# A change to a kernel

A Trainium2 kernel in raw Bass. Each change is traced through the code before it is run; then its result is given, and at the end why.

## The inputs

From the reference program:

~~~python
D_MODEL = 1024
BATCH = 1
SEQ = 256
DEPTH = 2
N_MIXERS = 2
N_LAYERS_A = (DEPTH + 1) // 2
N_LAYERS_B = DEPTH // 2
FOX_HEADS = 16
FOX_HEAD_DIM = D_MODEL // FOX_HEADS
Q_BLOCK = 128
FOX_IN = 4 * D_MODEL + FOX_HEADS
RET_HEADS = 4
RET_QK_DIM = D_MODEL // RET_HEADS
RET_V_DIM = 2 * D_MODEL // RET_HEADS
RET_CHUNK = 128
RET_IN = 2 * RET_HEADS * RET_QK_DIM + 2 * RET_HEADS * RET_V_DIM
N_GROUPS = 4
EXPERTS_PER_GROUP = 8
N_EXPERTS = N_GROUPS * EXPERTS_PER_GROUP
TOP_K = 2
EXPERT_FF = D_MODEL // 2
MOE_BLOCK = 128
EPS = 1e-6
NEG_INF = -1e30
ROPE_BASE = 10000.0
F32 = jnp.float32
CTX_LEN = 256
GRID_W = 64
MLSTM_HEADS = 4
MLSTM_HEAD_DIM = D_MODEL // 8
MLSTM_WIDTH = MLSTM_HEADS * MLSTM_HEAD_DIM
MLSTM_CHUNK = 128
FORGET_BIAS = 4.0
SGU_GROUPS = 4
SGU_WIDTH = D_MODEL // 4
SGU_CHUNK = 128
CONV_WIDTH = D_MODEL // 4
CONV_K = 31
MIX_WIDTH = MLSTM_WIDTH + SGU_WIDTH + CONV_WIDTH
FFN_HIDDEN = int(math.ceil(8 * D_MODEL / 3 / 256)) * 256
Q_OFF = 0
def setup_inputs(seed=0):
    out = dict(first_inputs(seed))
    for name, value in second_inputs(seed + 1).items():
        if name != "x":
            out[name + "_2"] = value
    return out
def setup_inputs(seed=0):
    import zlib
    import numpy as np
    out = dict(_drawn_inputs(seed))
    spreads = {}
    factors = {'ret_gn_gain': 4.829,
     'norm_mix': 3.15,
     'router_group_b': 5.827,
     'router_expert_b': 5.181,
     'norm1_g_2': 5.398,
     'mlstm_g_2': 39.253,
     'sgu_ln_g_2': 8.0,
     'sgu_ln_b_2': 8.0,
     'sgu_b_2': 8.0,
     'conv_b_2': 8.0,
     'conv_ln_g_2': 50.571,
     'conv_ln_b_2': 42.326,
     'norm2_g_2': 6.537,
     'final_g_2': 8.921}
    for name, (base, spread) in spreads.items():
        noise = np.random.default_rng([zlib.crc32(name.encode()), seed]).standard_normal(out[name].shape)
        drawn = base * np.exp(spread * noise) if base else spread * noise
        out[name] = __import__('jax').numpy.asarray(drawn.astype(out[name].dtype))
    for name, factor in factors.items():
        out[name] = (out[name] * factor).astype(out[name].dtype)
    return out
~~~

## The kernel

This version passes the check below. Parts that the changes do not touch are left out, as marked.

~~~python
import contextlib
from contextlib import ExitStack
import numpy as np
import concourse.bass as bass
from concourse import mybir
F32 = mybir.dt.float32
I32 = mybir.dt.int32
F32R = mybir.dt.float32r
ALU = mybir.AluOpType
ACT = mybir.ActivationFunctionType
AX = mybir.AxisListType
MUL, ADD, SUB, MAX, MIN = ALU.mult, ALU.add, ALU.subtract, ALU.max, ALU.min
P = 128
DM = 1024
KC = DM // P
T = 256
EPS = 1e-6
NEG = -1e30
NE = 32
NX = 15
# ... lines 21 to 24 left out
SLOT = 2048
# ... lines 26 to 31 left out
VEC = {}
# ... lines 33 to 45 left out
NROW = 1024
RET_TAB = {"cos": (0, 256), "sin": (256, 256), "dec": (512, 1024)}
class Sig:
    def __init__(self, sem):
        self.sem, self.n, self.value, self.final = sem, 0, {}, False
    def up(self, key, by=1):
        self.n += by
        assert not self.final or self.value[key] == self.n, (key, self.n)
        assert self.final or key not in self.value, key
        self.value[key] = self.n
        return self.sem, by
    def at(self, key):
        return self.sem, (self.value[key] if self.final else 1)
class Turns:
    def __init__(self, items, kept):
        self.items, self.at, self.spot, self.past, self.gone = items, 0, {}, {}, {}
        self.now = [None] * len(items)
        self.held = set()
        kept.append(self)
    def rewind(self):
        self.at, self.now = 0, [None] * len(self.items)
    def next(self, key):
        while self.at in self.held:
            self.at = (self.at + 1) % len(self.items)
        i = self.at
        self.at = (i + 1) % len(self.items)
        self.past[key], self.now[i] = self.now[i], key
        self.spot[key] = i
        return self.items[i]
    def __getitem__(self, key):
        return self.items[self.spot.get(key, 0)]
    def hold(self, key):
        self.held.add(self.spot[key])
    def release(self, key):
        self.held.discard(self.spot[key])
    def free(self, key, *events):
        self.gone.setdefault(key, [])
        self.gone[key] += [v for v in events if v not in self.gone[key]]
    def freed(self, key):
        return self.gone.get(self.past[key], [])
class Dry:
    def __init__(self):
        self.If = self.Else = lambda *_: contextlib.nullcontext()
    def then_inc(self, *_):
        return self
# ... lines 91 to 97 left out
def bc(ap, shape, *axes):
    for x in axes:
        ap = ap.unsqueeze(x)
    return ap.to_broadcast(shape)
def build(nc, A):
    ctx = ExitStack()
    with ctx:
        kept, sigs, names = [], {}, [0]
        def sig(name):
            if name not in sigs:
                sigs[name] = Sig(ctx.enter_context(nc.semaphore(name)))
            return sigs[name]
        def space(stack, name, *dims, dt=F32, rows=P):
            names[0] += 1
            a = stack.enter_context(nc.sbuf_tensor(f"{name}_{names[0]}", [rows, int(np.prod(dims))], dt))[:, :]
            if len(dims) == 2:
                a = a.rearrange("p (a b) -> p a b", a=dims[0])
            if len(dims) == 3:
                a = a.rearrange("p (a b c) -> p a b c", a=dims[0], b=dims[1])
            if len(dims) == 4:
                a = a.rearrange("p (a b c d) -> p a b c d", a=dims[0], b=dims[1], c=dims[2])
            return a
# ... lines 120 to 126 stand in the diff
        base_slots = [space(ctx, f"ring{i}_", SLOT) for i in range(3)]
        x = xr[:, :, T:2 * T]
        banks = Turns([ctx.enter_context(nc.psum_tensor(f"bank{i}", [P, 512], F32)) for i in range(8)], kept)
        def V(name, a=0, n=None):
            o, wd = VEC[name]
            return vec[:, o + a:o + (wd if n is None else a + n)]
# ... lines 133 to 137 left out
        eps, ones, ident = V("eps"), V("ones"), V("ident")
# ... lines 139 to 148 left out
        mod_set, mod_mm, mod_row, mod_turn, mod_out = (sig(f"mod_{n}") for n in ("set", "mm", "row", "turn", "out"))
        diag_p = sig("diagonal")
        gm_v, gw_p = sig("mod_gain"), sig("norm_weight")
# ... lines 152 to 155 left out
        def events_wait(e, events):
            for s, k in events:
                e.wait_ge(*s.at(k))
# ... lines 159 to 167 left out
            def __init__(self, landed):
                self.landed, self.spot, self.past, self.gone = landed, {}, {}, {}
                self.rewind()
                kept.append(self)
# ... lines 172 to 187 left out
            def view(self, room, key, a, b):
                return room.slots[self.spot.get(key, 0)][:, 0:a * b].rearrange("p (a b) -> p a b", a=a)
            def free(self, key, *events):
                self.gone[key] = list(events)
            def ready(self, key):
                return self.landed[self.spot.get(key, 0)].at(key)
        ring = Ring(landed)
        class Lane:
            def __init__(self, room):
                self.slots, self.common, self.opened, self.seen, self.loads = [room("lane", SLOT) for _ in range(NLANE)], 0, room.opened, set(), 0
                self.ring = Ring(lane_landed)
                kept.append(self)
# ... lines 200 to 202 left out
            def __init__(self, bank):
                self.bank, self.now, self.past, self.spot, self.gone = bank, [], {}, {}, {}
                kept.append(self)
# ... lines 206 to 211 left out
            def next(self, key):
                self.group([key])
                return self[key]
# ... lines 215 to 220 left out
            def hold(self, key):
                pass
            release = hold
            def free(self, key, *events):
                self.gone[key] = list(events)
            def freed(self, key):
                return [v for k in self.past[key] for v in self.gone.get(k, [])]
            def ends(self):
                return [v for k in self.now for v in self.gone.get(k, [])]
        class Room:
            def __init__(self, name, slots, before, opened):
                self.stack = ctx.enter_context(ExitStack())
                self.name, self.opened, self.seen = name, opened, set()
                self.common = min(slots, len(before.slots), before.keeps) if before else slots
                self.keeps, self.ring, self.loads = NSLOT, ring, 0
                self.slots = base_slots + [self(f"ring{i}_", SLOT) for i in range(3, slots)]
                kept.append(self)
# ... lines 238 to 270 left out
            def loads(self, sp, a, b):
                for it in self.items[a:b]:
                    if it["i"] == 0:
                        self.ring.load(sp, it["load"], self.room,
                                  it["jb"]["W"][it["g"] * P:(it["g"] + it["kn"]) * P, it["o"]:it["o"] + it["n"]], it["kn"], it["n"])
            def sp(self, sp):
                self.loads(sp, 0, len(self.items))
# ... lines 278 to 299 left out
                    dve.tensor_tensor(low.bitcast(F32R), src, high, SUB).then_inc(*lo.up(it["key"]))
# ... lines 301 to 389 left out
            def act(self, act):
                ahead = len(self.pairs.items)
                for it in self.items:
                    self.act_high(act, it["at"] + ahead)
                    yield it
                    self.evict(act, "a", ev_a, it)
            def dve(self, dve):
                ahead = len(self.pairs.items)
                for it in self.items:
                    self.dve_low(dve, it["at"] + ahead)
                    yield it
                    self.evict(dve, "v", ev_v, it)
# ... lines 402 to 409 left out
            def __init__(self, name, xs, n, sq, rs, ready, early=False, bk=banks):
                self.bk = bk
                self.name, self.x, self.n, self.sq, self.rs, self.ready, self.early = name, xs, n, sq, rs, ready, early
# ... lines 413 to 484 left out
            def __init__(self, name, xs, n, sq, rs1, rs2, g, gw, ready):
                super().__init__(name, xs, n, sq, rs2, ready)
                self.rs1, self.g, self.gw = rs1, g, gw
# ... lines 488 to 522 left out
            def __init__(self, name, xs, n, scratch, ready):
                self.name, self.x, self.n, self.scratch, self.ready = name, xs, n, scratch, ready
            def act(self, act, c):
                events_wait(act, self.ready(c))
                if c >= 2:
                    act.wait_ge(*early_p.at((self.name, c - 2)))
                act.activation(self.scratch[c % 2], self.x[:, c, :], ACT.Square).then_inc(*early_a.up((self.name, c)))
# ... lines 530 to 542 left out
            def __init__(self, name, xs, n, scratch, ready, diag):
                super().__init__(name, xs, n, scratch, ready)
                self.diag = diag
            def act(self, act, c):
                events_wait(act, self.ready(c))
                act.activation(self.scratch[c], self.x[:, c, :], ACT.Square).then_inc(*early_a.up((self.name, c)))
# ... lines 549 to 593 left out
        def out_proj_act(act, g, early):
# ... lines 595 to 599 left out
                    early.act(act, c)
# ... lines 601 to 677 stand in the diff
                    events_wait(e, self.ready(c))
# ... lines 679 to 698 left out
        def fox():
# ... lines 700 to 703 left out
            W = A["fox_w_in"][0]
            xt, tmp, rs = room("xt", KC, T), room("tmp", KC, T), room("rs", T)
# ... lines 706 to 712 stand in the diff
            mx_b = Turns([rs[:, 8 * i:8 * i + 8] for i in range(4)], kept)
            ot = xt
            g = V("norm_mix")
            xin, cin = (z.rearrange("p a t -> p (a t)").rearrange("p (a d) -> p a d", a=2) for z in (qt, kt))
            gate_room = gt.rearrange("p a t -> p (a t)")
            rows, rows_h, rows_o = gate_room[:, 0:NROW], gate_room[:, NROW:2 * NROW], v[:, 0, :]
# ... lines 719 to 721 left out
            X = lambda k: (xh[:, k, :], xl[:, k, :])
# ... lines 723 to 726 left out
            proj = Gemm("fox_in", room, [
# ... lines 728 to 742 left out
            outp = Gemm("fox_out", room, [
# ... lines 744 to 747 left out
            def sp(sp):
                sp.dma_start(vec, A["vec"]).then_inc(*vec_in.up("vec", 16))
                sp.dma_start(xin, A["x"][0].rearrange("(a p) d -> p a d", p=P)).then_inc(*x_in.up("x", 16))
                proj.loads(sp, 0, 4)
# ... lines 752 to 759 stand in the diff
                pool.dma_start(wr, A["wr"][0]).then_inc(*wr_in.up(0, 16))
                pool.wait_ge(*v_step.at("wf_zero"))
# ... lines 762 to 767 stand in the diff
# ... lines 768 to 819 left out
            def pe(pe):
# ... lines 821 to 840 left out
                events_wait(pe, in_done)
# ... lines 842 to 847 left out
                n.then_inc(*cq_p.up("fox"))
                for i in range(N + 2):
                    if i < N:
                        scores_pe(pe, i)
                    if 1 <= i <= N:
# ... lines 853 to 860 stand in the diff
            def out_high(act, last):
                if not last:
                    outp.act_high(act, 2)
                act.wait_ge(*av_v.at(N - 1 if last else N - 3))
                for k in chunks(last):
                    act.activation(xh[:, k, :].bitcast(F32R), ot[:, k, :], ACT.Copy).then_inc(*o_h.up(("fox", k)))
            def act(act):
# ... lines 868 to 880 left out
                act.wait_ge(*row_in.at("row"))
                act.activation(rows_h.bitcast(F32R), rows, ACT.Copy).then_inc(*row_a.up("high"))
                for it in proj.act(act):
                    if it["at"] == q_end + 1:
                        act.wait_ge(*wf_in.at(64))
                        act.activation(wfh.bitcast(F32R), wf, ACT.Copy).then_inc(*fw_h.up("fox"))
                    if it["at"] == q_end + 4:
                        act.wait_ge(*cum_v.at("abs"))
                        act.activation(cum, cum, ACT.Exp, scale=-1.0).then_inc(*a_step.up("fox_exp"))
# ... lines 890 to 896 stand in the diff
# ... lines 897 to 901 left out
                    if 1 <= i <= N:
# ... lines 903 to 906 left out
                        act.activation(pt, banks[("turned", i - 1)][:, :], ACT.Copy).then_inc(*wt_a.up(i - 1))
# ... lines 908 to 915 stand in the diff
                    dve.wait_ge(*o_h.at(("fox", k)))
                    dve.tensor_tensor(xl[:, k, :].bitcast(F32R), ot[:, k, :], xh[:, k, :], SUB).then_inc(*o_l.up(("fox", k)))
            def dve(dve):
# ... lines 919 to 932 left out
                for it in proj.dve(dve):
                    if it["at"] == q_end + 1:
                        dve.wait_ge(*fw_h.at("fox"))
                        dve.tensor_tensor(wfl.bitcast(F32R), wf, wfh, SUB).then_inc(*fw_l.up("fox"))
                    if it["at"] == q_end + 4:
# ... lines 938 to 945 left out
                        dve.tensor_tensor_scan(cum, bc(ones[:, 0:1], [P, T]), ncum, 0.0, MUL, ADD).then_inc(*cum_v.up("cum"))
# ... lines 947 to 949 left out
                        for q0 in (0, 64):
# ... lines 951 to 957 stand in the diff
                banks.free("cq", (cq_v, "fox"))
                dve.wait_ge(*cq_v.at("fox"))
                for i in range(N + 2):
                    if 1 <= i <= N:
# ... lines 962 to 966 left out
                        dve.tensor_tensor(s, s, bc(m[:, 4:4 + nh], [P, nh, nk], 2), MUL).then_inc(*sc_w.up(i - 1))
                        mx_b.free(i - 1, (sc_w, i - 1))
                    if i < N:
# ... lines 970 to 981 left out
                        dve.tensor_reduce(m[:, 0:nh], s, AX.X, MAX).then_inc(*v_step.up(("max", i)))
# ... lines 983 to 987 left out
                    if i >= 2:
# ... lines 989 to 991 left out
                        dve.tensor_tensor(ot[q0:q0 + 64, c0:c0 + nh, qb * P:(qb + 1) * P],
# ... lines 993 to 1002 stand in the diff
# ... lines 1003 to 1047 left out
                def up(b, k):
                    ring.load(sp, quarter("up", b, k), room, Wu[b, k * 256:(k + 1) * 256, :], 2, DM)
# ... lines 1050 to 1197 left out
                dve.tensor_tensor(hs[0:64, :], hs[0:64, :], pq[K("up", b)][64:128, 0:256], MUL).then_inc(*up_v.up(K(b)))
# ... lines 1199 to 1604 left out
        def ret(before, opened, x_ready):
# ... lines 1606 to 1609 left out
            W = A["ret_w_in"][0]
            tmp, rs = room("tmp", KC, T), room("rs", T)
            qt, kt, v, gt = room("qt", 4, 2, T), room("kt", 4, 2, T), room("v", 2, 2048), room("gt", 16, T)
# ... lines 1613 to 1619 stand in the diff
            tab = room("tab", 1536)
            cos, sin, dec = (tab[:, o:o + w] for o, w in RET_TAB.values())
            dec = dec.rearrange("p (h t) -> p h t", h=4)
            X = lambda k: (xh[:, k, :], xl[:, k, :])
            norm = Norm("ret", x, T, tmp, rs, x_ready)
            norm.split_to(gt[:, 0:KC, :], xh, xl, [(0, T, lambda c: g[:, c:c + 1], None)])
            proj = Gemm("ret_in", room, [
# ... lines 1627 to 1633 left out
            outp = Gemm("ret_out", room, [
                job(A["ret_w_out"][0], 16, DM, lambda k: (gth[:, k, :], gtl[:, k, :]), T, lambda k: [(o_l, ("ret", k // 4))],
                    v=lambda e, j, o, n, ps: e.tensor_tensor(x[:, j, :], ps, x[:, j, :], ADD))], pairs)
            x_done = lambda c: [(ev_v, outp.out(0, 512 * (c // 4), c % 4))]
            early = Early("early1", x, T, [tmp[:, 0, :], tmp[:, 1, :]], x_done)
# ... lines 1639 to 1650 stand in the diff
                at = 0
# ... lines 1652 to 1662 left out
            def pe(pe):
                norm.sums(pe)
                run(proj.pe(pe))
                def scores(h):
# ... lines 1667 to 1697 left out
                def centre(h):
                    pe.wait_ge(*rv_a.at((h, 2)))
                    column_sum(("mean", h), [o_b[h][:, e, :] for e in range(4)]).then_inc(*rc_p.up(h))
                def var(h):
# ... lines 1702 to 1708 stand in the diff
                norm.squares(act, 0)
# ... lines 1710 to 1714 left out
                def values(h):
# ... lines 1716 to 1723 left out
                def centre(h):
# ... lines 1725 to 1728 left out
                def var(h):
                    hs = slice(4 * h, 4 * h + 4)
                    act.wait_ge(*rn_p.at(h))
                    act.activation(rs, banks[("var", h)][:, 0:T], ACT.Sqrt, bias=eps, scale=1.0 / 512).then_inc(*rn_a.up(h))
                    banks.free(("var", h), (rn_a, h))
# ... lines 1734 to 1741 stand in the diff
                norm.squares(dve, 1)
                norm.rstd(dve)
                norm.split_dve(dve, {2: lambda: proj.dve_low(dve, 1), 4: lambda: proj.dve_low(dve, 2)})
# ... lines 1745 to 1775 left out
                def var(h):
# ... lines 1777 to 1787 left out
# ... lines 1788 to 1796 stand in the diff
# ... lines 1797 to 1806 left out
        def take(pe, bk, key, whole=False):
# ... lines 1808 to 1811 left out
        def residual(L, g0, v):
            mod = mods[:, 128 * L:128 * L + 96].rearrange("p (c v) -> p c v", v=2)
# ... lines 1814 to 1828 left out
        def mixer(L, v, get, part, room, bk, opened, npairs, wide, rate, deep, early_in=None, x_ready=None, xx=None, rs=None):
            K = lambda *k: (L, v, *k)
            states_only = v == 0 and L == 1
# ... lines 1832 to 1837 left out
            cva, cvg, ut = tm[:, 0:2, :], tm[:, 2:4, :], tm[:, 4:6, :]
            sv = tf[:, 1536:2048].rearrange("p (a b) -> p a b", a=2)
            dts = [tf[:, 512 * i:512 * i + 512].rearrange("p (h t) -> p h t", h=4) for i in range(2)]
            if not states_only:
                lngb, wst, st6, mv, sr = get("lngb", 2, 256), get("wst", 4, P), get("st6", 2, 6), get("mv", 2, 2), get("sr", 2)
                qt, on = get("qt", 4, T), get("on", 2, 512)
            kt, vn = get("kt", 4, T), get("vn", 2, 4, 129)
# ... lines 1845 to 1850 stand in the diff
# ... lines 1851 to 1875 left out
            W = A["w_in_2"][L]
# ... lines 1877 to 1919 left out
            if not states_only:
                in_done += [(ln_a, K("silu", 1)), (sgu_v, K("gated", 1))]
                outp = Gemm(f"{name}_out", room, [
                    job(A["w_out_2"][L], KC, DM, X, T, lambda k: [(o_l, (name, k))], wide=wide, fill=xx[:, 0], back=bool(v), v=residual(L, 16, v))], pairs2,
                    opened=None if v else [(yt_a, K(1, 3))], bk=bk)
# ... lines 1925 to 1932 left out
            outs = [] if states_only else [0, 1, 2, 3]
            final = [2, 3] if v else []
# ... lines 1935 to 1940 stand in the diff
            def pool(pool):
# ... lines 1942 to 1947 stand in the diff
                    pool.dma_start(lngb[:, 1, :], A["sgu_ln_b_2"][L:L + 1, :].to_broadcast([P, 256])).then_inc(*sgu_in.up(K(1), 16))
                    pool.dma_start(wst, A["sgu_wt"][L]).then_inc(*sgu_in.up(K(2), 16))
            def gate_rows_pe(pe):
                pe.wait_ge(*ev_a.at(proj.out(0, 0, 0)))
# ... lines 1952 to 2016 left out
            def state_before(i):
# ... lines 2018 to 2023 stand in the diff
                    yield
                    yield from norm_turns(lambda part: None)
                for it in proj.pe(pe):
                    if it is None:
# ... lines 2028 to 2033 stand in the diff
# ... lines 2034 to 2043 left out
                events_wait(pe, in_done)
# ... lines 2045 to 2079 left out
                if v:
# ... lines 2081 to 2086 stand in the diff
                    for h in range(4):
                        n = pe.transpose(bank[:, h * P:(h + 1) * P], hn[:, a, h * P:(h + 1) * P], ident)
# ... lines 2089 to 2137 left out
            def act(act):
# ... lines 2139 to 2162 left out
                act.activation(bks, bk_, ACT.Copy, scale=128 ** -0.5).then_inc(*bks_a.up(K()))
                yield
                for it in proj.act_paced(act):
                    if it is None:
                        yield
                        continue
# ... lines 2169 to 2174 stand in the diff
                        if at == sgu_at:
# ... lines 2176 to 2183 left out
                events_wait(act, in_done)
# ... lines 2185 to 2244 left out
                def ready():
                    dve.wait_ge(*gate_v.at(K(n[0])))
# ... lines 2247 to 2450 left out
            def dve(dve):
                events_wait(dve, opened)
                norm.squares(dve, 1)
# ... lines 2454 to 2460 stand in the diff
                    dve.tensor_tensor(gg, gm[:, 0, :, v], norm.g, MUL).then_inc(*nrm.up((name, "gain")))
# ... lines 2462 to 2472 left out
                for it in proj.dve_paced(dve):
                    if it is None:
# ... lines 2475 to 2480 stand in the diff
                                chains, taps = None, iter(()) if states_only else conv(dve)
                            if chains is None and next(taps, True):
# ... lines 2483 to 2559 left out
        def ffn(L, v, room, lane, bk, opened, pairs, wide, x_ready, early_in=None, rs=None):
# ... lines 2561 to 2563 left out
            xx = room("xx", KC, 2, T)
# ... lines 2565 to 2570 stand in the diff
            st, get = room.part()
            hx = get("hx", 22, 2, T)
# ... lines 2573 to 2575 left out
            norm = Norm(early_in or name, xs, T, sq, rs, x_ready, early=bool(early_in), bk=bk)
            norm.split_to(tm, xh, xl, gains(L, 1, 24, v))
            X = lambda k: (xh[:, k, :], xl[:, k, :])
            Wu = A["w_gu_2"][L]
            def gate_out(e, c, ps):
                s = sg.next(K(c))
                for q, k in sg.freed(K(c)):
                    e.wait_ge(*q.at(k))
                return e.activation(s, ps, ACT.Silu)
# ... lines 2585 to 2603 left out
                early = LastEarly("last", xs, T, [last_sq[:, c, :] for c in range(KC)], x_done, diag)
# ... lines 2605 to 2611 stand in the diff
                yield
                yield
# ... lines 2614 to 2620 stand in the diff
                else:
                    yield from down.pe(pe)
# ... lines 2623 to 2635 left out
            def act(act):
# ... lines 2637 to 2649 left out
                for it in up.act_paced(act):
                    if it is None:
# ... lines 2652 to 2657 stand in the diff
                else:
                    yield from down.act_paced(act)
            def dve(dve):
                events_wait(dve, opened)
                norm.squares(dve, 1)
# ... lines 2663 to 2669 stand in the diff
                else:
# ... lines 2671 to 2673 left out
                for it in up.dve_paced(dve):
                    if it is None:
# ... lines 2676 to 2689 stand in the diff
            return dict(sp=s["loads"], pool=s["pool"], **{k: lambda e, f=s[k]: run(f(e)) for k in ("pe", "act", "dve")})
# ... lines 2691 to 2703 left out
        def context_ffn(room, lane, bk, rs):
            pairs = pair_buffers(room, 2)
            _, x_done, xx, first = ffn(0, 0, room, lane, bk, [], pairs, 256, lambda c: [], rs=rs)
# ... lines 2707 to 2729 left out
            def sp(sp):
                for a, s in enumerate((x_out_a, x_out)):
                    sp.wait_ge(*s.at(("out", a + 2)))
                    sp.dma_start(A["out"][0, a * P:(a + 1) * P, :], res[:, a, :]).then_inc(*out_in.up(("out", a), 16))
                sp.wait_ge(*out_in.at(("out", 1)))
            def pe(pe):
                for i in range(1, 4):
                    early.turn(pe, i)
# ... lines 2738 to 2762 left out
        room, early, x_done, s = fox()
        stages.append(s)
        room, x_done, s = moe(0, room, ended(x_done, early), early, x_done, context_mixer,
                              (("up", 1), ("up", 3), "across", ("down", 0)), (), NE - 2)
        stages.append(s)
        room, early, x_done, s = ret(room, x_done(0), x_done)
        stages.append(s)
        room, x_done, s = moe(1, room, ended(x_done, early), early, x_done, context_ffn,
                              (("up", 0), ("up", 1), ("up", 2), ("up", 3), "across", ("down", 0)), (("down", 1),), NE)
        stages.append(s)
        early, opened = None, x_done(0)
        for L in range(2):
# ... lines 2775 to 2812 left out
    for which in range(2):
# ... lines 2814 to 2831 left out
        "zero": np.zeros((P, 1)), "eps": np.full((P, 1), EPS), "eps2": np.full((P, 1), EPS * EPS), "jota": np.tile(np.arange(NX), (P, 1)),
# ... lines 2833 to 2861 left out
    o, _ = VEC["bg"]
    v[0:16, o:o + 2] = b[:, 2048:2064].T
    o, _ = VEC["bf"]
# ... lines 2865 to 2903 left out
~~~

## The check

Each version is built for the chip and then run in the instruction-level simulator with its race detector on. The run must end, and the outputs must be finite and agree with the reference within bounds. A version can fail by a data race, a semaphore race, a deadlock, NaN or inf, wrong values, a read of memory that it has not written, or a refusal by the build. The simulator fills memory that was never written with NaN and refuses most reads of bytes that still belong to an earlier tile.

## Change 1, to the kernel above

~~~diff
--- before.py
+++ after.py
@@ -120,7 +120,7 @@
         xr = space(ctx, "xr", KC, 2 * T)
         vec = space(ctx, "vec", NVEC)
         row, ones_r, pick = space(ctx, "row", NROW), space(ctx, "ones_r", 1), space(ctx, "pick", 16)
-        mods = space(ctx, "mods", 256)
+        mods, c_silu = space(ctx, "mods", 256), space(ctx, "c_silu", KC, 2)
         states, last_m = [space(ctx, "state", 2, 4, 129) for _ in range(2)], space(ctx, "last_m", 2)
         eid = space(ctx, "eid", 2 * NX + 2, dt=I32, rows=1)
         zeros, spare, wr = space(ctx, "zeros", 1), space(ctx, "spare", 96), space(ctx, "wr", KC, 36)
@@ -601,77 +601,90 @@
             for c in range(4, KC):
                 early.act(act, c)
         class Modulation:
-            def __init__(self, L, room):
-                self.L, self.room = L, room
-                self.cs, self.sel2 = room("cs", KC, 32), room("sel2", 2)
-                self.rows = Turns([room("mod_row", 512) for _ in range(2)], kept)
-                self.mod = mods[:, 128 * L:128 * L + 96].rearrange("p (c v) -> p c v", v=2)
-            def sp(self, sp, i):
-                for g in range(2):
-                    ring.load(sp, ("mod", self.L, i, g), self.room, A["w_mod_2"][self.L, g * 512:(g + 1) * 512, 512 * i:512 * i + 512], 4, 512)
-            def setup_dve(self, dve):
-                dve.memset(self.cs, 0.0).then_inc(*mod_set.up((self.L, 0)))
-                dve.tensor_reduce(self.sel2, ident.rearrange("p (a b) -> p b a", a=4)[:, 0:2, :], AX.X, ADD).then_inc(
-                    *mod_set.up((self.L, 1)))
-            def setup_act(self, act):
-                act.wait_ge(*mod_set.at((self.L, 0)))
-                act.activation(self.cs[:, :, 0], V("cc"), ACT.Silu)
-                act.activation(self.cs[:, :, 1], V("c"), ACT.Silu).then_inc(*mod_row.up((self.L, "set")))
-            def pe(self, pe, i):
-                L = self.L
-                if i == 0:
-                    pe.wait_ge(*mod_row.at((L, "set")))
-                if i < 12:
-                    key = ("mod", L, i)
+            def __init__(self, name, room, rounds, first=0, row=None):
+                self.name, self.room = name, room
+                self.units = [(L, r, k) for L, r in rounds for k in range(KC)][first:]
+                self.cs = room("cs", KC, 32)
+                self.rows = Turns([room("mod_row", 512) if row is None else row], kept)
+            def ends(self, i):
+                return [self.units[u][:2] for u in self.at(i) if self.units[u][2] == KC - 1] if i >= 0 else []
+            def at(self, i):
+                n = len(self.units)
+                return range(min(n, -(-n * i // 12)), min(n, -(-n * (i + 1) // 12)))
+            def sp(self, sp, units):
+                for L, r, k in units:
+                    ring.load(sp, ("mod", L, r, k), self.room, A["w_mod_2"][L, k * P:(k + 1) * P, SLOT * r:SLOT * (r + 1)], 1, SLOT)
+            def silu_act(self, act):
+                act.activation(c_silu[:, :, 0], V("cc"), ACT.Silu)
+                act.activation(c_silu[:, :, 1], V("c"), ACT.Silu).then_inc(*mod_row.up("silu"))
+            def setup_pool(self, pool):
+                pool.memset(self.cs, 0.0).then_inc(*mod_set.up((self.name, "zero")))
+                pool.wait_ge(*mod_set.at((self.name, "zero")))
+                pool.wait_ge(*mod_row.at("silu"))
+                pool.tensor_scalar(self.cs[:, :, 0:2], c_silu, 1.0, None, MUL).then_inc(*mod_set.up(self.name))
+            def unit_pe(self, pe, unit):
+                L, r, k = unit
+                key = ("mod", L, r)
+                pe.wait_ge(*mod_set.at(self.name))
+                if k == 0:
                     banks.next(key)
-                    for s, k in banks.freed(key):
-                        pe.wait_ge(*s.at(k))
-                    for g in range(2):
-                        w = ring.view(self.room, ("mod", L, i, g), 4, 512)
-                        pe.wait_ge(*ring.ready(("mod", L, i, g)))
-                        for c in range(4):
-                            n = pe.matmul(banks[key][32 * c:32 * c + 32, :], self.cs[:, 4 * g + c, :], w[:, c, :],
-                                          start=g == 0, stop=g == 1, tile_position=(0, 32 * c))
-                        n.then_inc(*mod_mm.up((L, i, g)))
-                        ring.free(("mod", L, i, g), (mod_mm, (L, i, g)))
-                if i:
-                    key = ("turn", L, i - 1)
-                    rr = self.rows[(L, i - 1)]
-                    banks.next(key)
-                    for s, k in banks.freed(key):
-                        pe.wait_ge(*s.at(k))
-                    pe.wait_ge(*mod_row.at((L, i - 1)))
-                    for j in range(4):
-                        n = pe.matmul(banks[key][:, 2 * j:2 * j + 2], rr[:, j * P:(j + 1) * P], self.sel2, start=True, stop=True)
-                    n.then_inc(*mod_turn.up((L, i - 1)))
-            def act(self, act, i):
-                if i == 12:
+                    banks.hold(key)
+                    for s, q in banks.freed(key):
+                        pe.wait_ge(*s.at(q))
+                w = ring.view(self.room, ("mod", L, r, k), 4, 512)
+                pe.wait_ge(*ring.ready(("mod", L, r, k)))
+                for j in range(4):
+                    n = pe.matmul(banks[key][32 * j:32 * j + 32, :], self.cs[:, k, :], w[:, j, :], start=k == 0, stop=k == KC - 1,
+                                  tile_position=(0, 32 * j))
+                n.then_inc(*mod_mm.up((L, r, k)))
+                ring.free(("mod", L, r, k), (mod_mm, (L, r, k)))
+                if k == KC - 1:
+                    banks.release(key)
+            def row_act(self, act, L, r):
+                row = self.rows.next((L, r))
+                act.wait_ge(*mod_mm.at((L, r, KC - 1)))
+                for s, q in self.rows.freed((L, r)):
+                    act.wait_ge(*s.at(q))
+                act.activation(row, banks[("mod", L, r)][:, :], ACT.Copy).then_inc(*mod_row.up((L, r)))
+                banks.free(("mod", L, r), (mod_row, (L, r)))
+            def turn_pe(self, pe, L, r):
+                key, row = ("turn", L, r), self.rows[(L, r)]
+                banks.next(key)
+                for s, q in banks.freed(key):
+                    pe.wait_ge(*s.at(q))
+                pe.wait_ge(*mod_row.at((L, r)))
+                used = ident.rearrange("p (a b) -> p a b", a=4)[:, :, 0:2]
+                for j in range(4):
+                    n = pe.matmul(banks[key][:, 8 * j:8 * j + 8], row[:, j * P:(j + 1) * P], used, start=True, stop=True)
+                n.then_inc(*mod_turn.up((L, r)))
+                self.rows.free((L, r), (mod_turn, (L, r)))
+            def out_dve(self, dve, L, r):
+                key = ("turn", L, r)
+                mod = mods[:, 128 * L:128 * L + 96].rearrange("p (c v) -> p c v", v=2)
+                gm = mods[:, 128 * L + 96:128 * L + 128].rearrange("p (i c v) -> p i c v", i=2, c=8)
+                dve.wait_ge(*mod_turn.at((L, r)))
+                dve.tensor_tensor(mod[:, 16 * r:16 * r + 16, :].rearrange("p (j c) v -> p j c v", j=4),
+                                  banks[key][:, 0:32].rearrange("p (c j v) -> p j c v", c=4, j=4),
+                                  bc(V("b_mod", 48 * L + 16 * r, 16).rearrange("p (j c) -> p j c", j=4), [P, 4, 4, 2], 3), ADD).then_inc(
+                    *mod_out.up((L, r)))
+                banks.free(key, (mod_out, (L, r)))
+                if r == 1:
                     return
-                key, L = ("mod", self.L, i), self.L
-                rr = self.rows.next((L, i))
-                act.wait_ge(*mod_mm.at((L, i, 1)))
-                if i >= 2:
-                    act.wait_ge(*mod_turn.at((L, i - 2)))
-                act.activation(rr, banks[key][:, :], ACT.Copy).then_inc(*mod_row.up((L, i)))
-                banks.free(key, (mod_row, (L, i)))
-            def gains_dve(self, dve):
-                L = self.L
-                gm = mods[:, 128 * L + 96:128 * L + 128].rearrange("p (i c v) -> p i c v", i=2, c=8)
-                dve.wait_ge(*mod_out.at((L, 11)))
-                for i, (nm, sc) in enumerate((("norm1", 8), ("norm2", 32))):
-                    n = dve.scalar_tensor_tensor(gm[:, i], self.mod[:, sc:sc + 8, :], 1.0, bc(V(nm, 8 * L, 8), [P, 8, 2], 2), ADD, MUL)
-                n.then_inc(*gm_v.up(L))
-            def dve(self, dve, i):
-                if not i:
-                    return
-                L, key = self.L, ("turn", self.L, i - 1)
-                if i == 1:
-                    dve.wait_ge(*mod_set.at((L, 1)))
-                b = bc(V("b_mod", 48 * L + 4 * (i - 1), 4), [P, 4, 2], 2)
-                dve.wait_ge(*mod_turn.at((L, i - 1)))
-                dve.tensor_tensor(self.mod[:, 4 * (i - 1):4 * i, :], banks[key][:, 0:8].rearrange("p (c v) -> p c v", v=2), b, ADD).then_inc(
-                    *mod_out.up((L, i - 1)))
-                banks.free(key, (mod_out, (L, i - 1)))
+                i, nm, sc = ((0, "norm1", 8), None, (1, "norm2", 32))[r]
+                dve.wait_ge(*mod_out.at((L, r)))
+                dve.scalar_tensor_tensor(gm[:, i], mod[:, sc:sc + 8, :], 1.0, bc(V(nm, 8 * L, 8), [P, 8, 2], 2), ADD, MUL).then_inc(
+                    *gm_v.up((L, i)))
+            def step_pe(self, pe, i):
+                for u in self.at(i):
+                    self.unit_pe(pe, self.units[u])
+                for L, r in self.ends(i - 1):
+                    self.turn_pe(pe, L, r)
+            def step_act(self, act, i):
+                for L, r in self.ends(i):
+                    self.row_act(act, L, r)
+            def step_dve(self, dve, i):
+                for L, r in self.ends(i - 1):
+                    self.out_dve(dve, L, r)
         class FirstNorm(Norm):
             def squares(self, e, which, half):
                 for c in (4 * half + which, 4 * half + which + 2):
@@ -706,7 +719,7 @@
             qt, kt, gt, v = room("qt", KC, T), room("kt", KC, T), room("gt", KC, T), room("v", 2, DM)
             cum, ncum, wf = room("cum", T), room("ncum", T), room("wf", KC, P)
             cum_s = room("cum_s", T)
-            mod = Modulation(0, room)
+            mod = Modulation("fox", room, [(0, 0), (0, 1)])
             s_b = Turns([tmp[:, 2 * i:2 * i + 2, :].rearrange("p a t -> p (a t)") for i in range(2)] + [room("scores", 2 * T)], kept)
             p_b = Turns([tmp[:, 4 + 2 * i:6 + 2 * i, :].rearrange("p a t -> p (a t)") for i in range(2)], kept)
             cq = rs[:, 64:96].rearrange("p (a h) -> p a h", a=2)
@@ -752,8 +765,7 @@
                 sp.dma_start(cin, A["ctx_2"][0].rearrange("(a p) d -> p a d", p=P)).then_inc(*ctx_in.up("ctx", 16))
                 sp.dma_start(rows, A["row"]).then_inc(*row_in.up("row", 16))
                 proj.loads(sp, 4, len(proj.items))
-                for i in range(12):
-                    mod.sp(sp, i)
+                mod.sp(sp, mod.units)
                 outp.sp(sp)
             def pool(pool):
                 pool.wait_ge(*x_in.at("x"))
@@ -762,6 +774,7 @@
                 for q0 in (0, 64):
                     pool.dma_start(wf[:, :, q0:q0 + H], W[:, 4 * DM:4 * DM + H].rearrange("(a p) n -> p a n", p=P)).then_inc(
                         *wf_in.up(q0, 16))
+                mod.setup_pool(pool)
             def scores_pe(pe, i):
                 qb, nh, nk, h0 = batches[i]
                 key = ("sc", i)
@@ -853,8 +866,7 @@
                         turned_pe(pe, i - 1)
                     if i >= 2:
                         values_pe(pe, i - 2)
-                    if i < 13:
-                        mod.pe(pe, i)
+                    mod.step_pe(pe, i)
                 out_proj_pe(pe, outp, early)
             def chunks(last):
                 return range(KC - 2, KC) if last else range(KC - 2)
@@ -890,7 +902,7 @@
                         act.wait_ge(*a_step.at("fox_exp"))
                         act.activation(cum, cum, ACT.Ln, bias=ones[:, 0:1]).then_inc(*a_step.up("fox_ln"))
                 events_wait(act, in_done)
-                mod.setup_act(act)
+                mod.silu_act(act)
                 for i in range(N + 2):
                     if i < N:
                         qb, nh, nk, h0 = batches[i]
@@ -908,8 +920,7 @@
                         banks.free(("turned", i - 1), (wt_a, i - 1))
                     if i >= N:
                         out_high(act, i - N)
-                    if i < 13:
-                        mod.act(act, i)
+                    mod.step_act(act, i)
                 out_proj_act(act, outp, early)
             def out_low(dve, chunks):
                 for k in chunks:
@@ -951,7 +962,6 @@
                             n = dve.tensor_tensor(cum_s[q0 + 32:q0 + 32 + H, :].bitcast(F32R), cum[q0:q0 + H, :], cum_s[q0:q0 + H, :], SUB)
                         n.then_inc(*cum_v.up("ncum"))
                 events_wait(dve, in_done)
-                mod.setup_dve(dve)
                 mask = vec[:, VEC["mask_z"][0]:VEC["mask_z"][0] + 2 * P]
                 dve.wait_ge(*cq_p.at("fox"))
                 dve.tensor_copy(cq, banks["cq"][:, 0:2 * H].rearrange("p (a h) -> p a h", a=2)).then_inc(*cq_v.up("fox"))
@@ -993,10 +1003,8 @@
                                           banks[("values", i - 2)][q0:q0 + 64, 0:nh * P].rearrange("p (a t) -> p a t", a=nh),
                                           gt[q0:q0 + 64, c0:c0 + nh, qb * P:(qb + 1) * P], MUL).then_inc(*av_v.up(i - 2))
                         banks.free(("values", i - 2), (av_v, i - 2))
-                    if i < 13:
-                        mod.dve(dve, i)
+                    mod.step_dve(dve, i)
                 out_low(dve, range(2, KC))
-                mod.gains_dve(dve)
                 run(outp.dve(dve))
             room.close()
             return room, early.name, x_done, dict(sp=sp, pe=pe, act=act, dve=dve, pool=pool)
@@ -1613,7 +1621,7 @@
             qf, kf = qt.rearrange("p h c t -> p (h c) t"), kt.rearrange("p h c t -> p (h c) t")
             t4 = tmp.rearrange("p (a h) t -> p a h t", a=2)
             sts = Turns([room("st", 384) for _ in range(2)], kept)
-            mod = Modulation(1, room)
+            mod = Modulation("ret", room, [(0, 2), (1, 0)])
             o_b = Turns([tmp[:, 0:4, :], room("o", 4, T)], kept)
             sq = tmp[:, 4:8, :]
             gn, g = V("gn"), V("norm_mix", 8, 8)
@@ -1639,12 +1647,12 @@
             in_done = [(ev_a, proj.out(3, 1536, 3)), (rot, ("k", 6))]
             def sp(sp):
                 proj.sp(sp)
-                for i in range(12):
-                    mod.sp(sp, i)
+                mod.sp(sp, mod.units)
                 outp.sp(sp)
             def pool(pool):
                 events_wait(pool, opened)
                 pool.dma_start(tab, A["ret_tab"]).then_inc(*tab_in.up("tab", 16))
+                mod.setup_pool(pool)
             def schedule(scores, values, centre, norm_, step):
                 scores(0)
                 values(0)
@@ -1702,7 +1710,7 @@
                     pe.wait_ge(*rc_a.at(h))
                     column_sum(("var", h), [sq[:, e, :] for e in range(4)]).then_inc(*rn_p.up(h))
                 events_wait(pe, in_done)
-                schedule(scores, values, centre, var, lambda i: mod.pe(pe, i))
+                schedule(scores, values, centre, var, lambda i: mod.step_pe(pe, i))
                 out_proj_pe(pe, outp, early)
             def act(act):
                 events_wait(act, opened)
@@ -1734,8 +1742,7 @@
                     act.wait_ge(*rn_v.at(h))
                     act.activation(gth[:, hs, :].bitcast(F32R), gt[:, hs, :], ACT.Copy).then_inc(*o_h.up(("ret", h)))
                 events_wait(act, in_done)
-                mod.setup_act(act)
-                schedule(lambda h: None, values, centre, var, lambda i: mod.act(act, i))
+                schedule(lambda h: None, values, centre, var, lambda i: mod.step_act(act, i))
                 out_proj_act(act, outp, early)
             def dve(dve):
                 events_wait(dve, opened)
@@ -1788,9 +1795,7 @@
                     dve.wait_ge(*o_h.at(("ret", h)))
                     dve.tensor_tensor(gtl[:, hs, :].bitcast(F32R), gt[:, hs, :], gth[:, hs, :], SUB).then_inc(*o_l.up(("ret", h)))
                 events_wait(dve, in_done)
-                mod.setup_dve(dve)
-                schedule(scores, lambda h: None, centre, var, lambda i: mod.dve(dve, i))
-                mod.gains_dve(dve)
+                schedule(scores, lambda h: None, centre, var, lambda i: mod.step_dve(dve, i))
                 run(outp.dve(dve))
             room.close()
             return room, early.name, x_done, dict(sp=sp, pe=pe, act=act, dve=dve, pool=pool)
@@ -1845,6 +1850,7 @@
             graw, g_in, g_f, bks = tm[:, 6, :], get("g_in", T), get("g_f", T), get("bks", 4)
             rB, rU, rM = get("gB", T), get("gU", T), get("gM", T)
             nw = get("nw", 2, 2, P)
+            mod = Modulation(name, get, [(1, 1), (1, 2)], row=ut.rearrange("p a t -> p (a t)")) if v and not L else None
             gg, g2 = (get("gain", KC) for _ in range(2)) if v and not L else (None, None)
             if states_only:
                 pairs, part2 = npairs, get
@@ -1935,6 +1941,17 @@
             def late():
                 return [] if states_only else [w for w in range(2) if ln_at + 2 * w > end]
             def loads(e):
+                if mod:
+                    mod.sp(e, mod.units[0:1])
+                    proj.loads(e, 0, 2)
+                    mod.sp(e, mod.units[1:2])
+                    proj.loads(e, 2, 4)
+                    mod.sp(e, mod.units[2:8])
+                    proj.loads(e, 4, len(proj.items))
+                    outp.loads(e, 0, 4)
+                    mod.sp(e, mod.units[8:12])
+                    outp.loads(e, 4, len(outp.items))
+                    return
                 proj.sp(e)
                 if not states_only:
                     outp.sp(e)
@@ -1942,6 +1959,8 @@
                 events_wait(pool, opened)
                 if v and not L:
                     norm.weights(pool)
+                if mod:
+                    mod.setup_pool(pool)
                 pool.memset(vn[:, :, :, 128:129], 1.0).then_inc(*vone.up(K()))
                 if not states_only:
                     pool.dma_start(lngb[:, 0, :], A["sgu_ln_g_2"][L:L + 1, :].to_broadcast([P, 256])).then_inc(*sgu_in.up(K(0), 16))
@@ -2018,6 +2037,9 @@
                 return K(i - 2, 1) if i >= 2 else (L, 0, i + 2, 1) if v else K("zero")
             def pe(pe):
                 norm.sums(pe)
+                if mod:
+                    for unit in mod.units[0:8]:
+                        mod.unit_pe(pe, unit)
                 yield
                 yield
                 if not v:
@@ -2028,6 +2050,8 @@
                         yield
                         continue
                     at = it["at"]
+                    if mod and at == ends["gate"] + 4:
+                        mod.turn_pe(pe, 1, 1)
                     if at == ends["gate"] + 2:
                         gate_rows_pe(pe)
                     if not states_only:
@@ -2081,6 +2105,9 @@
                     turns = out_proj_turns(pe, outp, early)
                     next(turns)
                     next(turns)
+                if mod:
+                    for unit in mod.units[8:12]:
+                        mod.unit_pe(pe, unit)
                 for a in range(2):
                     bank = take(pe, bk, K("yt", a), whole=True)
                     pe.wait_ge(*hn_v.at(K(a)))
@@ -2169,6 +2196,8 @@
                     at = it["at"]
                     if at == ends["gate"] + 2:
                         gate_rows_act(act)
+                        if mod:
+                            mod.row_act(act, 1, 1)
                     if at == ends["gate"] + 3:
                         gate_logs_act(act)
                     if not states_only:
@@ -2454,7 +2483,9 @@
                 if v:
                     proj.dve_low(dve, 2)
                 yield
-                dve.wait_ge(*gm_v.at(L))
+                dve.wait_ge(*gm_v.at((L, 0)))
+                if not states_only:
+                    dve.wait_ge(*mod_out.at((L, 1)))
                 settle = iter(())
                 if v and not L:
                     gm = mods[:, 96:128].rearrange("p (i c v) -> p i c v", i=2, c=8)
@@ -2475,6 +2506,8 @@
                         yield
                         continue
                     at = it["at"]
+                    if mod and at == ends["gate"] + 5:
+                        mod.out_dve(dve, 1, 1)
                     if at > ends["gate"] + 2:
                         for _ in range(rate):
                             if chains is not None and next(chains, True):
@@ -2565,6 +2598,7 @@
             diag, last_sq = (room("diag", KC, P), room("last_sq", KC, T)) if v and L else (None, None)
             rs = room("rs", T) if rs is None else rs
             sg = Turns([room("sg", T) for _ in range(2)], kept)
+            mod = Modulation(name, room, [(1, 2)], 4) if v and not L else None
             st, get = room.part()
             sq, tm = get("sq", KC, T), get("tm", KC, T)
             st.close()
@@ -2605,7 +2639,15 @@
             elif v:
                 early = Early(f"next{L}{v}", xs, T, sg.items, x_done)
             def loads(e):
-                up.sp(e)
+                if mod:
+                    mod.sp(e, mod.units[0:1])
+                    up.loads(e, 0, 2)
+                    mod.sp(e, mod.units[1:2])
+                    up.loads(e, 2, 4)
+                    mod.sp(e, mod.units[2:4])
+                    up.loads(e, 4, len(up.items))
+                else:
+                    up.sp(e)
                 down.sp(e)
             def pe(pe):
                 norm.sums(pe)
@@ -2614,7 +2656,12 @@
                 if not v:
                     yield
                     yield from norm_turns(lambda part: None)
-                for _ in up.pe(pe):
+                if mod:
+                    for unit in mod.units:
+                        mod.unit_pe(pe, unit)
+                for it in up.pe(pe):
+                    if mod and it and it["at"] == 3:
+                        mod.turn_pe(pe, 1, 2)
                     yield
                 if early:
                     out_proj_pe(pe, down, early)
@@ -2652,6 +2699,8 @@
                         yield
                         continue
                     hidden_parts(act, it, 0)
+                    if mod and it["at"] == 2:
+                        mod.row_act(act, 1, 2)
                     yield
                 if early:
                     out_proj_act(act, down, early)
@@ -2663,7 +2712,7 @@
                 if v:
                     up.dve_low(dve, 1)
                 yield
-                dve.wait_ge(*gm_v.at(L))
+                dve.wait_ge(*gm_v.at((L, 1)))
                 norm.rstd(dve)
                 if v:
                     norm.split_dve(dve, {4: lambda: up.dve_low(dve, 2)})
@@ -2676,14 +2725,19 @@
                         yield
                         continue
                     hidden_parts(dve, it, 1)
+                    if mod and it["at"] == 4:
+                        mod.out_dve(dve, 1, 2)
                     yield
                 if early:
                     run(down.dve(dve))
                 else:
                     yield from down.dve_paced(dve)
             def pool(pool):
+                if v:
+                    events_wait(pool, opened)
+                if mod:
+                    mod.setup_pool(pool)
                 if v and L:
-                    events_wait(pool, opened)
                     early.pool(pool)
             return early if v and L else early and early.name, x_done, xx, dict(loads=loads, pe=pe, act=act, dve=dve, pool=pool)
         def in_one_go(s):
~~~

### Trace

1. Hunks in diff order.
- Context: `c_silu` [P, 8, 2] is added beside `mods`.
- `Modulation` is rewritten. A unit is one 128-row, 2048-column slab; a round r is eight units summed in one bank. `cs` is filled by Pool, `sel2` is gone, and there is one row buffer.
- Fox: rounds (0,0),(0,1), `setup_pool`, `silu_act`, and `step_*` in place of `mod.pe/act/dve`; setup and gains are dropped.
- Ret: the same with (0,2),(1,0); `cs` is now set by Pool after `opened`.
- Mixer v=1, L=0: (1,1) and half of (1,2). The row buffer is `ut`, loads are interleaved, and there is a turn and an output in the projection.
- Mixer waits: `gm_v.at((L, 0))` and `mod_out.at((L, 1))`.
- Ffn v=1, L=0: units 4..7 of (1,2), row at item 2, turn at 3, output at 4. The wait becomes `gm_v.at((L, 1))`, and Pool waits on `opened`.

2. Arithmetic of a round. `w[:, j, :]` is columns 2048r+512j to +512. It meets `cs[:, k, :]`, whose columns 0:2 are the two conditions, and lands in partitions 32j, 32j+1. Rows k*128 match chunk k of `cs`, as the old 4g+c did. The load is [P,1,2048] and the view 4x512 covers the same contiguous bytes.

3. Turning. `used = ident...[:, :, 0:2]` is [128,4,2] and picks partition 32a+v. Matmul j writes columns 8j+2a+v, holding column 2048r+512a+128j+p, so the chunk is 16r+4a+j. `"p (c j v) -> p j c v"` takes c as that matmul index and j as a; the destination index 4j+c equals 4a+j. The bias is split the same way. For r=2 the last chunk is 47. The layout closes.

4. Does accumulation survive the other matmuls between units? `start=k == 0` clears bits in one bank and one quadrant; the four column tiles are four quadrants. The Trainium skill's PSUM page gives the zero region as bank by written quadrants, so the four starts do not disturb each other. `banks.hold(key)` makes `next` skip this bank until k=7. In the turn bank each of four groups is a single matmul, so clearing bits loses no data.

5. Fox steps with n=16: i=0 gives units 0,1; i=1 gives 2; i=2 gives 3; i=3 gives 4,5; i=5 gives 7; i=6 gives 8; i=11 gives 15. Rows come at 5 and 11, turns at 6 and 12. The old code needed step 12 for `mod_out.at((L, 11))`, so step 12 exists in both schedules. At later i the ranges are empty.

6. Bank waits. A round's bank is reused only after `banks.free(("mod", L, r), (mod_row, ...))`. ACT posts the row in step 5 from a matmul PE issued in step 5. The one row buffer is rewritten at step 11 after `mod_turn` from step 6. Skipping the held bank leaves seven, but per-step allocations fell from five to about three. No cycle appears.

7. Semaphores. `mod_set` is raised only by Pool, `mod_row` only by ACT, `mod_mm` and `mod_turn` by PE, `mod_out` and `gm_v` by DVE. Keys `(name,"zero")`, `name` and `"silu"` each occur once. `gm_v` runs (0,0)=1, (0,1)=2, (1,0)=3, (1,1)=4, in stage order. No count can be met by a foreign increment.

8. Are values ready before use? Context mixer L=0 needs chunks 0..23: fox made r=0,1, and both waits stand. Context ffn L=0 needs `gm` i=1: ret made (0,2). States-only L=1 needs only (1,0), and its extra wait is guarded by `if not states_only`. Ffn needs shift chunks 24..31 from r=1; `gm_v((L,1))` follows a wait on a `mod_out` count above (L,1). For L=1, (1,1) and (1,2) finish in the L=0 mixer and ffn.

9. `cs`. Pool memsets, waits for that, waits for `silu`, then writes columns 0:2; PE waits `mod_set.at(self.name)`. Both operands are SBUF, legal for Pool. `c_silu` is persistent, so the later stages read live bytes. The earlier memset in ret needs the old room's bytes finished: `events_wait(pool, opened)` stands before it, as for the `tab` DMA. What `opened` covers at the `cs` bytes is in left-out lines. Ffn gains the wait for every v=1.

10. Does `ut` hold live data when the row is copied? ACT copies after `gate_rows_act`, and `gate_rows_pe` follows the gate's eviction, hence PE work that needed all of xh and xl; the norm's use of `tm` is over. PE reads the row at gate+4. A later write of `ut` is an eviction that waits for its own matmul. Which item that is lies in left-out lines. Matmuls complete in program order (TensorE page), so an item after the turn is safe.

11. Turn in the mixer: ACT posts the row at gate+2, PE turns at gate+4, DVE writes at gate+5. Each waits only on an earlier item. In ffn the order 2, 3, 4 is the same. `it` may be None in PE and `mod and it` guards it.

12. Could the ring deadlock in the mixer? SP loads u0, items 0-1, u1, items 2-3, u2..u7; PE consumes all eight units before any projection item. Items split into pairs by ACT and DVE free their slots without PE. An item beyond the pairs would hold its slot until PE reaches item 0. With one load per item, u7 is load 11 and item 3 is load 5, so if item 3 is the first item beyond the pairs it binds only with six slots or fewer. `npairs`, the slot count and the sharing by `it["i"]` are left out. In ffn only u3 (load 7) precedes, which is easier.

13. Held bank across stages: (1,2) is taken in the mixer after `in_done` and released at k=7 in ffn, before `up`. `rewind` does not clear `held`, but the release empties it within the same pass. `banks[key]` is found by `spot`, so the ffn instance reaches the same bank, and its own `cs` holds the same values.

14. Space: fox and ret lose a 2 KiB row and `sel2`; ffn L=0 gains 3 KiB, while L=1 already takes 12 KiB for `diag` and `last_sq`. The mixer gains 1 KiB; its total cannot be formed.

15. Weighing: layout, accumulation, counts and readiness close. The riskiest new access is the row written into `ut`, closed on its early side by the gate chain before `mod.row_act(act, 1, 1)`. Still open are the mixer's ring order, first in rank as a possible hang, and then the extent of `opened` over the early memset. No printed line shows a failure; a pass is forecast.

Verdict before the run: it passes the check (chance of passing: 70 in 100).

### Result

The version passed the check. It also gave the right result on a Trainium2 chip.

## Why change 1 passed

A near version failed with a data race:

~~~text
RaceCondition: Single-core race (core 0)
WRITE(hx_267) without proper synchronization with prior op READ(mod_row_269) which is PE instruction #10733, but this WRITE is only synchronized with PE instructions through #10730.
Prior Instruction I-15827 :  PE Matmult out=[dt.float32@bank6_set+16:[[512, 128], [1, 8]]] in=[dt.float32@vec_2_set+383:[[1283, 128], [32, 4], [1, 2]], dt.float32@mod_row_269_set+256:[[512, 128], [1, 128]]] start_tensor_calc=True stop_tensor_calc=True tile_size=(128, 128) tile_position=(0, 0) 
[cut]
~~~

From that version to this one:

~~~diff
--- before.py
+++ after.py
@@ -2599,4 +2599,5 @@
             rs = room("rs", T) if rs is None else rs
             sg = Turns([room("sg", T) for _ in range(2)], kept)
+            mod = Modulation(name, room, [(1, 2)], 4) if v and not L else None
             st, get = room.part()
             sq, tm = get("sq", KC, T), get("tm", KC, T)
@@ -2611,5 +2612,4 @@
             X = lambda k: (xh[:, k, :], xl[:, k, :])
             Wu = A["w_gu_2"][L]
-            mod = Modulation(name, room, [(1, 2)], 4) if v and not L else None
             def gate_out(e, c, ps):
                 s = sg.next(K(c))
~~~

The change adds `Modulation` objects in `mixer` and in `ffn` to those of fox and ret, and for the one in `ffn` the place where it takes its bytes decides. `mod = Modulation(name, room, [(1, 2)], 4) if v and not L else None` stands before either `room.part()`. Its `cs` and `mod_row` are therefore reserved before the temporary parts that hold `sq`, `tm` and `hx`, and share no bytes with them.

The near version made the same object after `Wu = A["w_gu_2"][L]`. Its race is between a write of `hx_267` and a PE read of `mod_row_269`. Those are two names on common bytes, numbered in the order that placement gives: `hx`, then `cs`, then the row. Likely the part holding `hx` is closed in the left-out lines, so `room(...)` reused its bytes.

The read is a turn matmul: output `+16`, row `+256` and `[[32, 4], [1, 2]]` on `vec` fit j=2 of `turn_pe`. The write was ordered with PE only through #10730, and the read is #10733. The waits that guard an `hx` write do not cover the turn, and with separate bytes they need not. The rule comes from the message: a write must be ordered after an earlier read of the same bytes.

The rest holds as the trace argued: a held bank, single-engine counters, and rows turned before reuse.

The trace in hindsight. The forecast was right. Steps 2 to 8 closed the layout, accumulation, counts and readiness, but no step asked where `ffn`'s `mod_row` lies relative to `hx`. Step 14 counted only its size, and step 15 named the row in `ut` as the riskiest access.

Step 5 is false at "i=6 gives 8": the range is from 8 to ceil(112/12)=10, so units 8 and 9. The rows at 5 and 11 stand. Step 9 is too wide at "Ffn gains the wait for every v=1": with L=1 Pool already waited on `opened` before `early.pool(pool)`, so only L=0 gains it.

The pass settles the ring order left open in step 12, the extent of `opened` in step 9 and the unformed space total in step 14, for this build. Steps 9, 10 and 12 rested partly on left-out lines.

To carry over. When a change adds buffers to a stage whose scratch is taken in temporary parts that are opened and closed, check where in the allocation order each new buffer is made, and whether a part closed before it can give it bytes that are still used under another name.
